# A change to a kernel

A Trainium2 kernel in raw Bass. Each change is traced through the code before it is run; then its result is given, and at the end why.

## The inputs

From the reference program:

~~~python
D_MODEL = 1024
BATCH = 1
SEQ = 256
DEPTH = 2
D_MIX = D_MODEL
HG_WIDTH = D_MIX // 2
HG_HEAD_DIM = 128
HG_HEADS = HG_WIDTH // HG_HEAD_DIM
HG_CHUNK = 64
NSA_WIDTH = D_MIX - HG_WIDTH
NSA_HEAD_DIM = 64
NSA_HEADS = NSA_WIDTH // NSA_HEAD_DIM
NSA_KV_GROUPS = 2
NSA_HPG = NSA_HEADS // NSA_KV_GROUPS
CMP_BLOCK = 32
CMP_STRIDE = 16
CMP_HIDDEN = 128
SLC_BLOCK = 64
SLC_TOPK = 16
SLC_LOCAL = 2
WINDOW = 512
Q_BLOCK = 64
N_BUCKETS = 32
MAX_DISTANCE = 128
D_FF = ((8 * D_MODEL // 3 + 255) // 256) * 256
ALPHA = (2.0 * DEPTH) ** 0.25
BETA = (8.0 * DEPTH) ** -0.25
KV_W = NSA_KV_GROUPS * NSA_HEAD_DIM
SPLIT_SIZES = (HG_WIDTH, HG_WIDTH, HG_WIDTH, HG_WIDTH, NSA_WIDTH, KV_W, KV_W, KV_W, KV_W, KV_W, KV_W, 3 * NSA_HEADS)
D_IN = sum(SPLIT_SIZES)
NEG = -1e30
BIG = 1e9
PLE_DIM = 256
Q_BLOCK_2 = 128
EPS = 1e-6
MLA_HEADS = 8
MLA_Q_RANK = 256
MLA_KV_RANK = 128
MLA_NOPE = 64
MLA_ROPE = 32
MLA_V = 64
ROPE_THETA = 10000.0
DIFF_HEADS = 4
DIFF_QK = 64
DIFF_V = 128
def setup_inputs(seed=0):
    out = dict(first_inputs(seed))
    for name, value in second_inputs(seed + 1).items():
        if name != "x":
            out[name + "_2"] = value
    return out
def setup_inputs(seed=0):
    import zlib
    import numpy as np
    out = dict(_drawn_inputs(seed))
    spreads = {}
    factors = {'hg_lb_param': 3.218,
     'hg_norm_w': 8.0,
     'cmp_pos_k': 8.0,
     'cmp_pos_v': 8.0,
     'rel_bias': 6.722,
     'g_q_lora_2': 8.0,
     'g_kv_lora_2': 7.511,
     'g_mla_q_2': 8.0,
     'g_mla_k_2': 8.0,
     'lam_q2_2': 6.424,
     'lam_k2_2': 3.379,
     'g_win_q_2': 7.715,
     'g_win_k_2': 8.0,
     'conv_b_2': 4.36,
     'g_ple_in_2': 5.563}
    for name, (base, spread) in spreads.items():
        noise = np.random.default_rng([zlib.crc32(name.encode()), seed]).standard_normal(out[name].shape)
        drawn = base * np.exp(spread * noise) if base else spread * noise
        out[name] = jnp.asarray(drawn.astype(out[name].dtype))
    for name, factor in factors.items():
        out[name] = (out[name] * factor).astype(out[name].dtype)
    return out
~~~

## The kernel

This version passes the check below. Parts that the changes do not touch are left out, as marked.

~~~python
from contextlib import ExitStack
import numpy as np
import concourse.bass as bass
from concourse import mybir
F32 = mybir.dt.float32
F32R = mybir.dt.float32r
ACT = mybir.ActivationFunctionType
ALU = mybir.AluOpType
AX = mybir.AxisListType
P = 128
S = 256
T = S // P
D = 1024
KT = D // P
FF = 2816
FT = FF // P
L = 2
HD = 4
NEG = -1e30
ALPHA = (2.0 * L) ** 0.25
# ... lines 21 to 41 left out
def ffn_order():
    order = []
    for i in range(FT):
# ... lines 45 to 47 left out
    return order + [f"down{FT - 1}"]
# ... lines 49 to 56 left out
def banks1():
# ... lines 58 to 81 left out
    work("lna0", "lna1", "lna2", "lna3", "yt0", "yt1", "yt2", "yt3", *[f"gu{i}" for i in range(FT)])
# ... lines 83 to 85 left out
def banks2():
# ... lines 87 to 116 left out
    work("yt0", "yt1", "yt2", "yt3", *[f"gu{i}" for i in range(FT)])
    out.extend([("down0", 0), ("down1", 2)])
    work("zt0", "zt1", "zt2", "zt3")
# ... lines 120 to 123 left out
class Layer:
    def __init__(self, block, reg):
        self.block, self.reg = block, reg
class Count:
    def __init__(self, sem, per_layer, before=0):
        self.sem, self.per, self.before = sem, per_layer, before
        self.seen = [0, 0]
    def __call__(self, at, n):
        base = self.before + (L * self.per[0] if at.block else 0)
        if self.per[at.block] == 0:
            return self.sem, base + n
        return self.sem, at.reg * self.per[at.block] + (base + n)
class Banks:
# ... lines 137 to 149 left out
    def bank(self, at, name):
        return self.use[at.block][name][0]
    def value(self, at, name, plus):
        bank, k = self.use[at.block][name]
        before = L * self.per[0][bank] if at.block else 0
        return at.reg * self.per[at.block][bank] + (before + k + plus)
# ... lines 156 to 159 left out
    def read(self, at, name):
        return self.free_sem[self.bank(at, name)], self.value(at, name, 2)
# ... lines 162 to 164 left out
        return self.free_sem[self.bank(at, name)], 1
PER_LAYER = dict(
    act_step=(10, 25), dve_step=(33, 86), pool_step=(0, 2),
    x_hi=(10, 20), x_ready=(4, 6), mean=(4, 0), rstd=(4, 0),
    blocks_ready=(1, 0), blocks_hi=(1, 0), blocks_lo=(1, 0), hid_bias=(1, 0), hid_ready=(1, 0),
    lb_diff=(1, 0), lb_exp=(1, 0), soft=(1, 0), sig_in=(3, 0), sig=(3, 0),
    decay_in=(9, 0), decay=(8, 0), q_decay=(8, 0), k_decay=(8, 0), pv_done=(9, 0),
    ho_squared=(1, 0), ho_rstd=(2, 0), ho_done=(1, 0), ho_hi=(1, 0), ho_lo=(1, 0),
# ... lines 173 to 179 stand in the diff
    mla_roped=(0, 1), od_squared=(0, 1), od_rstd=(0, 1), sink_in=(0, 1), sink_exp=(0, 1), o3_ready=(0, 1),
    gate_sig=(0, 8), merge_ready=(0, 8), merge_hi=(0, 8), merge_lo=(0, 8), conv_ready=(0, 22),
    ple_sig=(0, 4), ple_done=(0, 4),
)
LO = [("dve", 0, 5), ("dve", 1, 5), ("pool", 0, 2), ("dve", 2, 5), ("dve", 3, 5), ("pool", 1, 2), ("dve", 4, 5)]
CONSTS = dict(ident=(0, 128), level=(128, 448), valid=(576, 32), own_head=(608, 8), row=(616, 512))
N_CONST = 616 + 512
PARAM1 = dict(lbp=(0, 8), layer=(8, 1), gnorm=(9, 1), pos=(10, 32), w2k=(42, 64), w2v=(106, 64))
# ... lines 188 to 191 left out
N_PARAM2 = 578
def program(nc, stream, x_in, consts_in, onehot_in, rb_in, flip_in, param1_in, rows1_in,
            pos_in, freq_in, band_in, param2_in, rows2_in, pe_in, out):
    ctx = ExitStack()
    base_units = [0, L * N1]
    n_units = [N1, N2]
    total_units = L * (N1 + N2)
    with ctx:
        top = [nc.sbuf_base + (-nc.sbuf_base) % 32]
        def sb(name, shape, dtype=F32, at=None):
            size = 4 * int(np.prod(shape[1:]))
            if at is None:
                at = top[0]
                top[0] += size + (-size) % 32
            assert at + size <= nc.sbuf_usable_end, (name, at + size)
            return nc.alloc_sbuf_tensor_at(name, shape, dtype, offset=at)
        def sem(name):
            return ctx.enter_context(nc.semaphore(name))
# ... lines 210 to 217 left out
        ones = sb("ones", [P, P])
        mean_ones = sb("mean_ones", [P, P])
        eps5 = sb("eps5", [P, 1])
        eps6 = sb("eps6", [P, 1])
        stat = sb("stat", [P, 64])
        o_base = top[0]
        o_t_hi = sb("o_t_hi", [P, 12, S], F32R)
        o_t_lo = sb("o_t_lo", [P, 12, S], F32R)
# ... lines 226 to 231 stand in the diff
        bias = sb("bias", [P, NH, 384])
        bias_c = sb("bias_c", [P, T, NH, 16])
        one = 4 * D
        hgrn = top[0]
        hq = sb("hq", [P, HD, S])
        log_f = sb("log_f", [P, HD, S])
        hk = sb("hk", [P, HD, S])
        hv = sb("hv", [P, T, 512])
# ... lines 240 to 261 left out
        blocks_hi, blocks_lo = blocks_hl[:, :, :, 0, :], blocks_hl[:, :, :, 1, :]
        z = sb("z", [P, 4, 384], at=hgrn)
        p_t = sb("p_t", [P, 2, 384], at=hgrn + 2 * one)
        no = sb("no", [P, T, 512], at=hgrn + 5 * one)
        no2 = sb("no2", [P, 512], at=hgrn + 6 * one)
        junk = sb("junk", [P, D], at=hgrn + 4 * one)
        gs = sb("gs", [P, 2, S], at=hgrn + 3 * one)
        hs = sb("hs", [P, 2, S], at=hgrn + 3 * one + one // 2)
# ... lines 270 to 276 stand in the diff
        y = sb("y", [P, T, D])
        top[0] = y_at
        o3 = sb("o3", [P, T, 3 * 512])
        gl_at = top[0]
        gl = sb("gl", [P, 24, S])
        z_at = top[0]
        z2 = sb("z2", [P, 4, 512])
        sq2 = sb("sq2", [P, T, 512])
# ... lines 285 to 305 left out
        pe_t = sb("pe_t", [P, 2, S], at=dv_at)
        pe_hi = sb("pe_hi", [P, 2, S], F32R, at=dv_at + one // 2)
        pe_lo = sb("pe_lo", [P, 2, S], F32R, at=dv_at + one)
# ... lines 309 to 333 left out
        def par2(name):
            a, n = PARAM2[name]
            return param2[:, a:a + n]
        ident = const("ident")
        banks = Banks([sem(f"bank_full{b}") for b in range(8)], [sem(f"bank_free{b}") for b in range(8)],
                      [banks1(), banks2()])
# ... lines 340 to 342 left out
        before = dict(unit_begun=RING, x_ready=2, lo_dve=RING - 2, lo_pool=3)
        c = {}
        for name, per in PER_LAYER.items():
            c[name] = Count(sem(name), per, before.get(name, 0))
        unit_begun = Count(sem("unit_begun"), (N1, N2), RING)
        hi_done = Count(sem("hi_done"), (N1, N2))
        lo_dve = Count(sem("lo_dve"), (N1 // RING * 5, N2 // RING * 5), 5)
        lo_pool = Count(sem("lo_pool"), (N1 // RING * 2, N2 // RING * 2), 2)
        x_hi, x_ready = c["x_hi"], c["x_ready"]
        setup_pe, setup_dve, setup_pool = sem("setup_pe"), sem("setup_dve"), sem("setup_pool")
# ... lines 353 to 361 stand in the diff
                for g in range(2):
                    src = b[64 * g:64 * g + 64, two]
                    dst = blocks[64 * two:64 * two + 64, kv, :, 16 * g:16 * g + 15]
                    for half in range(2):
                        yield dst[:, 8 * half:8 * half + 8, :], src[:, :, half:half + 15]
        def read_p(eng, at, i):
            eng.wait_ge(*banks.full(at, f"p{i}"))
            if i >= 2:
# ... lines 370 to 377 left out
            else:
                ins = eng.activation(target, source, ACT.Copy)
# ... lines 380 to 386 left out
        def read_p2(eng, at, i):
# ... lines 388 to 393 left out
            else:
                ins = eng.activation(target, source, ACT.Copy)
            ins.then_inc(*banks.frees(at, f"p{i}"))
        def read_mt(eng, at, n):
# ... lines 398 to 402 left out
            else:
                ins = eng.activation(target, source, ACT.Copy)
# ... lines 405 to 412 left out
        class Step:
            def __init__(self, eng, count):
                self.eng, self.count, self.n = eng, count, 0
                self.block = 0
# ... lines 417 to 422 left out
            def end(self, name):
                want = PER_LAYER[name][self.at.block]
                if self.n != want:
                    print("STEPS", name, self.at.block, self.n, "table has", want)
        block = ctx.enter_context(nc.Block())
        @block.sync
        def _(sp):
            sp.dma_start(x[:], x_in.rearrange("(t p) d -> p t d", p=P)).then_inc(x_in_sem, 16)
            sp.dma_start(consts[:], consts_in).then_inc(consts_in_sem, 16)
# ... lines 432 to 437 stand in the diff
            with sp.Fori(0, (total_units + RING) // RING) as r:
                for i in range(RING):
                    engine, rank, per_round = LO[i]
                    sp.wait_ge((lo_pool if engine == "pool" else lo_dve).sem, r * per_round + (rank + 1))
                    sp.dma_start(raw[:, i, :], stream[bass.ds(r * RING + i, 1)].rearrange("a p n -> (a p) n")
                                 ).then_inc(raw_full[i], 16)
# ... lines 444 to 449 stand in the diff
            def start(self, at):
                self.at, self.next = at, RING - 1
            def prefetch(self, at):
                self.at, self.next = at, 0
                self.upto(RING - 1)
            def upto(self, end):
                for u in range(self.next, end):
                    i = u % RING
                    if self.part == "hi":
                        self.eng.wait_ge(*unit_landed(self.at, u))
                        self.eng.wait_ge(*unit_begun(self.at, u - RING + 2))
                        self.eng.activation(w_hi[:, i, :], raw[:, i, :], ACT.Copy).then_inc(hi_done.sem, 1)
                    elif LO[i][0] == self.part:
                        self.eng.wait_ge(*hi_done(self.at, u + 1))
                        self.eng.tensor_tensor(w_lo[:, i, :], raw[:, i, :], w_hi[:, i, :].bitcast(F32),
                                               ALU.subtract).then_inc(
# ... lines 466 to 469 left out
        def unit_landed(at, u):
            rounds = base_units[at.block] // RING + u // RING + 1
            return raw_full[u % RING], at.reg * (16 * (n_units[at.block] // RING)) + 16 * rounds
        @block.tensor
        def _(pe):
            def use_unit(at, u):
                pe.wait_ge(*lo_taken(at, u))
            def feature_major(at, u, target, hi, lo, kts, begin=True, w0=0, k0=0, arrive=None):
# ... lines 478 to 480 left out
                for kt in range(kts):
                    if arrive and kt % 2 == 0:
                        pe.wait_ge(*banks.read(at, f"{arrive}{kt // 2}"))
                    w = slice(w0 + kt * P, w0 + (kt + 1) * P)
# ... lines 485 to 520 left out
            def feed_forward(at, uid, hidden_hi, hidden_lo):
                for i in range(FT + 1):
                    if i < FT:
# ... lines 524 to 530 left out
                    if i >= 1:
# ... lines 532 to 536 left out
                        ends = token_major(at, uid[f"down{k}"], wide(0), hidden_hi, hidden_lo, k % 2, 1, D, k == 0, k == FT - 1)
                ends[0].then_inc(*banks.fills(at, "down0"))
                ends[1].then_inc(*banks.fills(at, "down1"))
            def first_block(at):
                uid = place(UNITS1)
                for j in range(4):
                    if j == 0:
                        pe.wait_ge(*x_ready(at, 0))
# ... lines 545 to 554 left out
                for kv in range(2):
                    for half in range(2):
                        u = uid[f"w1{'kv'[kv]}{half}"]
                        use_unit(at, u)
                        for j in range(8):
                            w = slice(j * P, (j + 1) * P)
# ... lines 561 to 680 left out
                def nsa_weigh(i):
# ... lines 682 to 689 left out
                    o = slice(h * 64, h * 64 + 64)
# ... lines 691 to 730 left out
                pe.wait_ge(*params(at))
                add_rows(at, ["lna0", "lna1", "lna2", "lna3"], 0)
                for j in range(4):
                    if j == 0:
                        pe.wait_ge(*x_ready(at, 2))
# ... lines 736 to 738 left out
            def second_block(at):
# ... lines 740 to 753 left out
                def heads_turned(name, n, slot, first, blocks_k):
                    pe.wait_ge(*banks.free(at, name))
                    pe.wait_ge(*c["head_ready"](at, n))
                    b = bank[banks.bank(at, name)]
                    for k in range(blocks_k):
                        for t in range(T):
                            mm = pe.transpose(b[:, k * S + t * P:k * S + (t + 1) * P],
                                              qn[:, slot, t, (first + k) * P:(first + k + 1) * P], ident)
# ... lines 762 to 768 stand in the diff
                    transposed(at, f"xt{j}", lambda k, t: y[:, t, (2 * j + k) * P:(2 * j + k + 1) * P])
                pe.wait_ge(*params(at))
                add_rows(at, ["gp0", "gp1"], 0, rows2)
                pe.wait_ge(*banks.free(at, "c"))
                feed([f"c{k}" for k in range(4)], x_t_hi, x_t_lo, pair_of(0, 416), 2, 416, ["c"],
                     arrive="xt")
                pe.wait_ge(*banks.free(at, "dq"))
                feed([f"dq{k}" for k in range(4)], x_t_hi, x_t_lo, pair_of(2, 512), 2, 512, ["dq"])
# ... lines 777 to 807 left out
                def scores2(i):
# ... lines 809 to 819 left out
                    if i < WIN:
                        rows_of = slice(64 * (i % 2), 64 * (i % 2) + 64)
                        q, k = dq_t[rows_of, i // 2, :], dk_t[rows_of, i // 2, :]
                    elif i < MLA:
                        rows_of = slice(64 * (h // 4), 64 * (h // 4) + 64)
# ... lines 825 to 838 left out
                def weigh2(i):
# ... lines 840 to 845 left out
                    for t in range(T):
                        for kk in range(T):
                            if i < WIN:
                                v, o = dv[:, kk, (i % 4) * P:(i % 4 + 1) * P], slice((i % 4) * P, (i % 4 + 1) * P)
                            elif i < MLA:
                                v, o = sv[:, kk, 64 * (h // 4):64 * (h // 4) + 64], slice(64 * h, 64 * h + 64)
                            else:
                                v, o = mv[:, kk, h, :], slice(64 * h, 64 * h + 64)
# ... lines 854 to 925 left out
            with pe.Fori(0, L) as l:
                first_block(Layer(0, l))
            with pe.Fori(0, L) as l:
                second_block(Layer(1, l))
        @block.scalar
        def _(act):
            step = Step(act, c["act_step"])
            split = Splitter(act, "hi")
            def load_params(at):
                act.wait_ge(*x_ready(at, 0))
                act.dma_start(param1[:], param1_in[bass.ds(at.reg, 1)].rearrange("a p n -> (a p) n")
                              ).then_inc(params_loaded.sem, 16)
                act.dma_start(rows1[:], rows1_in[bass.ds(at.reg, 1)].rearrange("a p n -> (a p) n")
                              ).then_inc(params_loaded.sem, 16)
            def round_bank(at, name, target, n):
                act.wait_ge(*banks.full(at, name))
                act.activation(target, bank[banks.bank(at, name)][:, 0:n], ACT.Copy).then_inc(x_hi.sem, 1)
            def read_bank(at, name, target, source, func=ACT.Copy):
# ... lines 944 to 954 left out
            def first_block(at):
# ... lines 956 to 961 left out
                act.wait_ge(*params(at))
                split.ahead(uid["kc"])
                act.wait_ge(*banks.full(at, "kc"))
                for n, (dst, src) in enumerate(block_copies("kc", 0)):
                    ins = act.activation(dst, src, ACT.Copy)
                ins.then_inc(*banks.frees(at, "kc"))
                split.ahead(uid["vc"])
                for h in range(4):
                    split.ahead(uid[f"hg{h}"])
                    read_bank(at, f"hg{h}", hg[:, h, :], lambda b: b[:, 0:S], ACT.Silu)
                    if h == 0:
# ... lines 973 to 975 left out
                        act.activation(blocks_hi, blocks[:], ACT.Copy).then_inc(c["blocks_hi"].sem, 1)
# ... lines 977 to 1036 left out
                for i in range(2 * NH + LAG1):
# ... lines 1038 to 1043 left out
                    if i == 2:
                        act.wait_ge(*c["ho_done"](at, 1))
                        act.activation(o_t_hi[:, 0:4, :], t1[:], ACT.Copy).then_inc(c["ho_hi"].sem, 1)
                    if i >= LAG1 and (i - LAG1) % 2 == 0:
                        read_p(act, at, i - LAG1)
                for j in range(2):
                    round_bank(at, f"nt{j}", o_t_hi[:, 4 + 2 * j:6 + 2 * j, :], 512)
                split.ahead(uid["wo7"])
# ... lines 1052 to 1058 stand in the diff
                                   ).then_inc(c["gate_silu"].sem, 1)
                    act.wait_ge(*banks.read(at, f"gu{i}"))
                    if i >= 2:
                        act.wait_ge(*unit_begun(at, uid[f"down{i - 2}"] + 2))
                    act.activation(hs_hi[:, i % 2, :], hs[:, i % 2, :], ACT.Copy).then_inc(c["h_hi"].sem, 1)
                split.ahead(N1 - 1)
# ... lines 1065 to 1078 stand in the diff
                    step(act.activation(sq2[:].rearrange("p t n -> p (t n)"), x[:, t, :], ACT.Square,
                                        accum_out=stat[:, 4 + t:5 + t]))
                    step(act.activation(stat[:, 6 + t:7 + t], stat[:, 4 + t:5 + t], ACT.Ln, bias=eps6[:],
                                        scale=1.0 / D))
                    act.activation(stat[:, 8 + t:9 + t], stat[:, 6 + t:7 + t], ACT.Exp, scale=-0.5
                                   ).then_inc(c["x_rstd"].sem, 1)
            def round_gained(at, name, target, gain, kts=2):
                act.wait_ge(*banks.full(at, name))
                for k in range(kts):
                    ins = act.activation(target[:, k, :], bank[banks.bank(at, name)][:, k * S:(k + 1) * S], ACT.Copy,
# ... lines 1089 to 1101 left out
                step(act.activation(v, v, ACT.Ln, bias=eps6[:], scale=scale))
                act.activation(v, v, ACT.Exp, scale=-0.5).then_inc(c["head_rstd"].sem, 1)
            def read_heads(at, name, target, gain):
                act.wait_ge(*banks.full(at, name))
                n = target.shape[1] * S if len(target.shape) == 3 else S
                act.activation(target, bank[banks.bank(at, name)][:, 0:n], ACT.Copy, scale=gain
                               ).then_inc(*banks.frees(at, name))
            def second_block(at):
# ... lines 1110 to 1120 stand in the diff
                for t in range(T):
                    act.wait_ge(*banks.full(at, f"pp{t}"))
                    for h in range(2):
                        ins = act.activation(e[:, t, h * 512:h * 512 + 512], bank[2 * t + h][:], ACT.Copy)
                    ins.then_inc(*banks.frees(at, f"pp{t}"))
                for j in range(4):
                    round_gained(at, f"xt{j}", x_t_hi[:, 2 * j:2 * j + 2, :],
                                 lambda k: par2("g_mix")[:, 2 * j + k:2 * j + k + 1])
# ... lines 1129 to 1133 left out
                act.activation(stat[:, 18:20], stat[:, 16:18], ACT.Exp, scale=-0.5).then_inc(c["ple_rstd"].sem, 2)
                split.ahead(uid["c3"])
                act.wait_ge(*banks.full(at, "c"))
                for t in range(T):
# ... lines 1138 to 1140 left out
                    step(act.activation(kr[:, t, :], bank[t][:, 384:416], ACT.Copy))
# ... lines 1142 to 1152 left out
                act.wait_ge(*c["gains_ready"](at, 1))
# ... lines 1154 to 1156 left out
                for t in range(T):
                    ins = act.activation(dv[:, t, :], bank[2 + t][:], ACT.Copy)
# ... lines 1159 to 1165 left out
                for t in range(T):
                    act.activation(sv[:, t, :], bank[2 + t][:, P:2 * P], ACT.Copy)
# ... lines 1168 to 1172 left out
                for h in range(2):
                    ins = act.activation(qk[:, 0, 4 * h:4 * h + 4, :].rearrange("p n d -> p (n d)"),
                                         bank[h][:, 0:384], ACT.Copy)
# ... lines 1176 to 1179 left out
                for h in range(2):
                    b = bank[h][:].rearrange("p (n two d) -> p n two d", two=2, d=64)
                    act.activation(qk[:, 0, 8 + 4 * h:12 + 4 * h, 0:64], b[:, :, 0, :], ACT.Copy)
                    ins = act.activation(mv[:, 0, 4 * h:4 * h + 4, :], b[:, :, 1, :], ACT.Copy)
                ins.then_inc(*banks.frees(at, "ukv0"))
                act.activation(qk[:, 0, 8:16, 64:96], kr[:, 0, :].unsqueeze(1).broadcast_to([P, 8, 32]), ACT.Copy
# ... lines 1186 to 1228 left out
                for m in range(8):
                    if m >= 2:
                        act.activation(gl[:, 3 * m:3 * m + 3, :], gl[:, 3 * m:3 * m + 3, :], ACT.Sigmoid
                                       ).then_inc(c["gate_sig"].sem, 1)
                    split.ahead(uid[f"br{(3 * m + 2) // 2}"])
                    act.wait_ge(*c["merge_ready"](at, m + 1))
                    act.activation(x_t_hi[:, m, :], merged[:, m % 2, :], ACT.Copy).then_inc(c["merge_hi"].sem, 1)
                split.ahead(uid["wo7"])
                act.preload_act_table_set("natural_log_exp_and_others")
                rms_stats(at, 1)
# ... lines 1239 to 1245 stand in the diff
                    act.wait_ge(*banks.read(at, f"gu{i}"))
                    if i >= 2:
                        act.wait_ge(*unit_begun(at, uid[f"down{i - 2}"] + 2))
                    act.activation(hs2_hi[:, i % 2, :], hs2[:, i % 2, :], ACT.Copy).then_inc(c["h_hi"].sem, 1)
                split.ahead(uid[f"down{FT - 1}"])
                act.preload_act_table_set("natural_log_exp_and_others")
                rms_stats(at, 2)
# ... lines 1253 to 1258 stand in the diff
                        act.wait_ge(*banks.full(at, f"pg{n // 2}"))
                    if n >= 2:
                        act.wait_ge(*c["ple_done"](at, n - 1))
                    act.activation(ple[:, n % 2, :], bank[n][:], ACT.Sigmoid).then_inc(c["ple_sig"].sem, 1)
                step.end("act_step")
            act.wait_ge(table_dve, 1)
            for t in range(T):
                ins = act.activation(dist[:, t, :], pos_f[:, 0:S], ACT.Abs, scale=-1.0, bias=pos_f[:, S + t:S + t + 1])
# ... lines 1267 to 1272 left out
            for (c0, n, first) in ((0, P, P), (P, S, 0)):
                act.dma_start(bias_r[:, :, c0:c0 + n],
                              bass.AP(rev_dram.tensor, first, [[1, P], [384, NH], [1, n]])).then_inc(bias_loaded, 16)
            act.wait_ge(setup_pool, POOL_SETUP)
            split.prefetch(Layer(0, 0))
            with act.Fori(0, L) as l:
                first_block(Layer(0, l))
            with act.Fori(0, L) as l:
                second_block(Layer(1, l))
        @block.vector
        def _(dve):
            step = Step(dve, c["dve_step"])
            split = Splitter(dve, "dve")
            def rest_of_bank(at, name, hi_count, hi, target):
                dve.wait_ge(*x_hi(at, hi_count))
                dve.tensor_tensor(target, bank[banks.bank(at, name)][:].rearrange("p (k s) -> p k s", s=S),
                                  hi.bitcast(F32), ALU.subtract).then_inc(*banks.frees(at, name))
            def layer_norm(at, which, sums, rows):
# ... lines 1291 to 1303 left out
                for t in range(T):
# ... lines 1305 to 1317 left out
                    for h in range(2):
# ... lines 1319 to 1324 left out
                        elif h == 1:
                            ins.then_inc(x_ready.sem, 1)
                dve.wait_ge(*x_ready(at, which * T + T))
                dve.nop().then_inc(*banks.frees(at, f"{rows}3"))
            def first_block(at):
# ... lines 1330 to 1334 left out
                dve.wait_ge(*params(at))
# ... lines 1336 to 1339 left out
                dve.tensor_tensor(lbc[:, 20:24], a0, m, ALU.subtract)
                dve.tensor_tensor(lbc[:, 24:28], a1, m, ALU.subtract).then_inc(c["lb_diff"].sem, 1)
# ... lines 1342 to 1350 left out
                dve.tensor_tensor(blocks_lo, blocks[:], blocks_hi.bitcast(F32), ALU.subtract
# ... lines 1352 to 1367 left out
                step(dve.tensor_tensor(lb, lb, lbc[:, 20:24], ALU.subtract))
                step(dve.tensor_scalar(lb, lb, par1("layer"), None, ALU.mult))
# ... lines 1370 to 1383 left out
                dve.scalar_tensor_tensor(log_f[:], log_f[:], 0.0, t1[:], ALU.min, ALU.subtract
# ... lines 1385 to 1419 left out
                def decays(n):
# ... lines 1421 to 1423 left out
                    if n == 0:
                        v = e.rearrange("p (h t s) -> p h t s", h=HD, t=T)
                        b = log_f[:].rearrange("p h (t s) -> p h t s", t=T)
                        dve.tensor_tensor(v[:, :, 0, :], b[:, :, 0, P - 1:P].broadcast_to([P, HD, P]), b[:, :, 0, :],
                                          ALU.subtract)
                        dve.tensor_copy(v[:, :, 1, :], b[:, :, 1, :]).then_inc(c["decay_in"].sem, 1)
                    else:
# ... lines 1431 to 1434 left out
                        dve.tensor_tensor(v[:, :, 0, :], ref, b[:, :, 0, :], ALU.subtract)
                        dve.tensor_tensor(v[:, :, 1, :], b[:, :, 1, :], ref, ALU.subtract
# ... lines 1437 to 1491 left out
                dve.tensor_tensor(zc3, zc3, mc.unsqueeze(2).broadcast_to([P, 16, 16]), ALU.subtract
# ... lines 1493 to 1509 left out
                for i in range(2 * NH + LAG1):
# ... lines 1511 to 1530 left out
                    if i == 3:
                        dve.wait_ge(*c["ho_hi"](at, 1))
                        dve.tensor_tensor(o_t_lo[:, 0:4, :], t1[:], o_t_hi[:, 0:4, :].bitcast(F32), ALU.subtract
# ... lines 1534 to 1565 left out
                    if t == 0:
                        step(ins)
                ins.then_inc(c["no_ready"].sem, 1)
                dve.nop().then_inc(*banks.frees(at, "ow"))
                for j in range(2):
                    rest_of_bank(at, f"nt{j}", 5 + j, o_t_hi[:, 4 + 2 * j:6 + 2 * j, :], o_t_lo[:, 4 + 2 * j:6 + 2 * j, :])
                split.ahead(uid["wo7"])
                layer_norm(at, 0, "mix", "lna")
# ... lines 1574 to 1579 stand in the diff
                        dve.wait_ge(*c["h_hi"](at, i - 1))
                    dve.tensor_tensor(hs[:, i % 2, :], gs[:, i % 2, :], bank[banks.bank(at, f"gu{i}")][:, S:2 * S], ALU.mult
                                      ).then_inc(*banks.frees(at, f"gu{i}"))
                    dve.wait_ge(*c["h_hi"](at, i + 1))
                    dve.tensor_tensor(hs_lo[:, i % 2, :], hs[:, i % 2, :], hs_hi[:, i % 2, :].bitcast(F32), ALU.subtract
                                      ).then_inc(c["h_lo"].sem, 1)
                split.ahead(N1 - 1)
                layer_norm(at, 1, "down", "lnb")
                step.end("dve_step")
            def rms_apply(at, which):
                for t in range(T):
                    dve.wait_ge(*c["x_rstd"](at, 2 * which + t + 1))
                    dve.tensor_scalar(y[:, t, :], x[:, t, :], stat[:, 8 + t:9 + t], None, ALU.mult
                                      ).then_inc(c["y_ready"].sem, 1)
            def rest_gained(at, name, hi_count, hi, target, gain, kts=2):
                dve.wait_ge(*x_hi(at, hi_count))
                for k in range(kts):
# ... lines 1597 to 1602 stand in the diff
                                  sq2[:, :, 0:64 * heads].rearrange("p t (h d) -> p t h d", d=64), AX.X, ALU.add
                                  ).then_inc(c["head_ms"].sem, 1)
            def head_scale(at, name, n, heads, b0, slot):
                dve.wait_ge(*c["head_rstd"](at, n))
                r = head_ms[:, 0:T * heads].rearrange("p (t h) -> p t h", t=T)
                for t in range(T):
                    ins = dve.tensor_tensor(qn[:, slot, t, 0:64 * heads].rearrange("p (h d) -> p h d", d=64),
                                            bank[b0 + t][:, 0:64 * heads].rearrange("p (h d) -> p h d", d=64),
# ... lines 1611 to 1618 left out
            def weighted(target, b0, r, heads):
                for t in range(T):
                    ins = dve.tensor_tensor(target(t).rearrange("p (h d) -> p h d", h=heads),
                                            bank[b0 + t][:].rearrange("p (h d) -> p h d", h=heads),
                                            r[:, :, t].unsqueeze(2).broadcast_to([P, heads, 512 // heads]), ALU.mult)
                return ins
            def second_block(at):
                uid = place(UNITS2)
# ... lines 1627 to 1635 stand in the diff
                                  ).then_inc(c["lam_sums"].sem, 1)
                dve.tensor_scalar(par2("g_dq"), par2("g_dq"), 0.125, None, ALU.mult)
                dve.tensor_scalar(par2("g_sq"), par2("g_sq"), 0.125, None, ALU.mult)
                dve.tensor_scalar(par2("g_do"), par2("g_do"), par2("lam_init")[:, 1:2], None, ALU.mult
                                  ).then_inc(c["gains_ready"].sem, 1)
                dve.wait_ge(*c["lam_exp"](at, 1))
                step(dve.tensor_tensor(lam[:, 2:3], lam[:, 1:2], lam[:, 0:1], ALU.subtract))
                step(dve.tensor_tensor(lam[:, 2:3], lam[:, 2:3], par2("lam_init")[:, 0:1], ALU.subtract))
# ... lines 1644 to 1647 left out
                dve.wait_ge(*c["ple_rstd"](at, 2))
# ... lines 1649 to 1671 left out
                dve.wait_ge(*c["gains_ready"](at, 1))
# ... lines 1673 to 1697 left out
                for i in range(ITEMS + 2):
# ... lines 1699 to 1726 left out
                    if i == 7:
# ... lines 1728 to 1736 left out
                        dve.tensor_tensor(x1, x1, a2, ALU.subtract)
# ... lines 1738 to 1793 left out
                for m in range(8):
# ... lines 1795 to 1810 left out
                    dve.tensor_tensor(x_t_lo[:, m, :], v, x_t_hi[:, m, :].bitcast(F32), ALU.subtract
                                      ).then_inc(c["merge_lo"].sem, 1)
                split.ahead(uid["wo7"])
                def add_to_x(name, which):
                    for t in range(T):
                        dve.wait_ge(*banks.full(at, f"{name}{t}"))
                        for h in range(2):
                            v = x[:, t, h * 512:h * 512 + 512]
                            ins = dve.tensor_tensor(v, v, bank[2 * t + h][:], ALU.add)
                        ins.then_inc(x_ready.sem, 1)
                        dve.wait_ge(*x_ready(at, 2 * which + t + 1))
                        dve.nop().then_inc(*banks.frees(at, f"{name}{t}"))
                add_to_x("wo", 0)
                rms_apply(at, 1)
                for j in range(4):
# ... lines 1826 to 1831 stand in the diff
                        dve.wait_ge(*c["gate_silu"](at, i - 1))
                    g, v, w = bank[banks.bank(at, f"gu{i}")][:, 0:S], cv[:, i % 2, :], par2("conv")[:, 3 * i:3 * i + 3]
                    step(dve.tensor_scalar(v, g, w[:, 1:2], par2("conv_b")[:, i:i + 1], ALU.mult, ALU.add))
                    step(dve.scalar_tensor_tensor(v[:, 1:S], g[:, 0:S - 1], w[:, 0:1], v[:, 1:S], ALU.mult, ALU.add))
                    dve.scalar_tensor_tensor(v[:, 0:S - 1], g[:, 1:S], w[:, 2:3], v[:, 0:S - 1], ALU.mult, ALU.add
                                             ).then_inc(c["conv_ready"].sem, 1)
                    dve.wait_ge(*c["gate_silu"](at, i + 1))
                    if i >= 2:
# ... lines 1840 to 1843 left out
                    dve.tensor_tensor(hs2_lo[:, i % 2, :], hs2[:, i % 2, :], hs2_hi[:, i % 2, :].bitcast(F32), ALU.subtract
                                      ).then_inc(c["h_lo"].sem, 1)
                split.ahead(uid[f"down{FT - 1}"])
# ... lines 1847 to 1852 left out
                for n in range(4):
# ... lines 1854 to 1860 left out
                    if h:
                        dve.wait_ge(*c["ple_done"](at, n + 1))
                        dve.nop().then_inc(x_ready.sem, 1)
# ... lines 1864 to 1900 left out
            with dve.Fori(0, L) as l:
                first_block(Layer(0, l))
            with dve.Fori(0, L) as l:
                second_block(Layer(1, l))
        @block.gpsimd
        def _(pool):
# ... lines 1907 to 1964 left out
            pool.nop().then_inc(x_ready.sem, 2)
            split.prefetch(Layer(0, 0))
            with pool.Fori(0, L) as l:
                first_block(Layer(0, l))
            with pool.Fori(0, L) as l:
                second_block(Layer(1, l))
def columns(w):
    k, n = w.shape
    return w.reshape(k // P, P, n // P, P).transpose(2, 1, 0, 3).reshape(n // P, P, k)
def rows(w, kts):
    k, n = w.shape
    tiles = w.reshape(k // P, P, n)
    out = []
    for i in range(0, k // P, kts):
        part = tiles[i:i + kts]
        part = part.transpose(1, 0, 2).reshape(P, -1)
        out.append(np.concatenate([part, np.zeros((P, UNIT - part.shape[1]), np.float32)], axis=1))
    return np.stack(out)
def ffn_units(gate, up, down):
    g, u, d = columns(gate), columns(up), rows(down, 1)
    parts = []
    for i in range(FT):
# ... lines 1987 to 1989 left out
    return np.stack(parts + [d[FT - 1]])
def stream_first(a, l):
# ... lines 1992 to 1995 left out
    parts = [columns(kc), columns(vc), columns(g),
             a["cmp_w1_k"][l].reshape(2, 8, P, P).transpose(0, 2, 1, 3).reshape(2, P, UNIT),
             a["cmp_w1_v"][l].reshape(2, 8, P, P).transpose(0, 2, 1, 3).reshape(2, P, UNIT),
             columns(f), columns(q), rows(v, 2), columns(nq[:, pair]), columns(ks), columns(kw), rows(np.concatenate([vs, vw, gt], axis=1), 3),
             rows(a["w_out"][l], 1), ffn_units(a["w_ffn_gate"][l], a["w_ffn_up"][l], a["w_ffn_down"][l])]
    out = np.concatenate(parts)
    assert out.shape[0] == N1, out.shape
    return out
def stream_second(a, l):
# ... lines 2005 to 2007 left out
    by_tile = columns(gl).reshape(3, 8, P, UNIT).transpose(1, 0, 2, 3).reshape(24, P, UNIT)
    branch = np.stack([columns(a["w_branch_2"][l, b]) for b in range(3)], axis=1)
    branch = branch.reshape(12, 2, P, 512).transpose(0, 2, 1, 3).reshape(12, P, UNIT)
# ... lines 2011 to 2013 left out
    out = np.concatenate(parts)
    assert out.shape[0] == N2, out.shape
    return out
def params_second(a):
    def tiles(name, n):
        return a[name].reshape(L, n, P).transpose(0, 2, 1)
    def twice(name):
        return np.concatenate([a[name]] * 2, axis=1)[:, :, None]
    def everywhere(v):
        return np.broadcast_to(v[:, None, :], (L, P, v.shape[1]))
    conv = a["conv_w_2"].reshape(L, 3, FT, P).transpose(0, 3, 2, 1).reshape(L, P, 3 * FT)
    lam_init = np.array([0.8 - 0.6 * np.exp(-0.3 * l) for l in range(L)])
    parts = [tiles("g_mix_2", 8), tiles("g_ffn_2", 8), tiles("g_ple_in_2", 8), tiles("g_q_lora_2", 2),
             tiles("g_kv_lora_2", 1), twice("g_diff_q_2"), twice("g_diff_k_2"), twice("g_win_q_2"), twice("g_win_k_2"),
             a["g_diff_out_2"][:, :, None], conv, tiles("conv_b_2", FT), everywhere(a["g_mla_q_2"]),
             everywhere(a["g_mla_k_2"]), everywhere(a["win_sink_2"]), everywhere(a["lam_q1_2"]), everywhere(a["lam_q2_2"]),
             everywhere(a["lam_k1_2"]), everywhere(a["lam_k2_2"]),
# ... lines 2031 to 2037 stand in the diff
    return np.where(dist < 16, dist, np.minimum(large, 31))
def shape_constants():
    c = np.zeros((P, N_CONST), np.float32)
    p = np.arange(P)
    c[:, 0:P] = np.eye(P)
    for n, s in enumerate(LEVELS):
        t = p[(p // s) % 2 == 1]
        c[:, 128 + 64 * n:192 + 64 * n] = ((p[:, None] // (2 * s) == t[None, :] // (2 * s))
                                           & ((p[:, None] // s) % 2 == 0))
# ... lines 2047 to 2052 left out
    onehot = np.zeros((33, 384), np.float32)
# ... lines 2054 to 2057 left out
def kernel(**inputs):
# ... lines 2059 to 2062 left out
    stream = np.concatenate([stream_first(a, l) for l in range(L)] + [stream_second(a, l) for l in range(L)]
                            + [np.zeros((RING, P, UNIT), np.float32)])
    lbp = a["hg_lb_param"].reshape(L, HD, P).transpose(2, 0, 1).reshape(P, L * HD)
    cmp_pos = np.concatenate([a[f"cmp_pos_{kv}"].reshape(L, 16, P).transpose(0, 2, 1) for kv in "kv"], axis=2)
    param1 = np.concatenate([np.stack([lbp] * L), np.stack([np.full((P, 1), float(l), np.float32) for l in range(L)]),
                             a["hg_norm_w"].reshape(L, P, 1), cmp_pos, a["cmp_w2_k"], a["cmp_w2_v"]], axis=2)
    rows1 = np.stack([a["ln1_g"], a["ln1_b"], a["ln2_g"], a["ln2_b"]], axis=1)
    rb = np.concatenate([a["rel_bias"], np.full((1, 8), NEG, np.float32)])
    positions = a["positions_2"].reshape(S)
    pos = np.concatenate([np.broadcast_to(positions, (P, S)), positions.reshape(T, P).T], axis=1)
# ... lines 2073 to 2083 stand in the diff
        arrays[name] = np.ascontiguousarray(arrays[name])
        args.append(nc.dram_tensor(f"{name}", arrays[name].shape,
                                   mybir.dt.int32 if name == "positions" else F32, kind="ExternalInput").ap())
    args.append(nc.dram_tensor("y_out", (S, D), F32, kind="ExternalOutput").ap())
    program(nc, *args)
    r = run_bass_kernel_spmd(nc, [arrays], core_ids=[0])
    return r.results[0]["y_out"].reshape(1, S, D)
~~~

## The check

Each version is built for the chip and then run in the instruction-level simulator with its race detector on. The run must end, and the outputs must be finite and agree with the reference within bounds. A version can fail by a data race, a semaphore race, a deadlock, NaN or inf, wrong values, a read of memory that it has not written, or a refusal by the build. The simulator fills memory that was never written with NaN and refuses most reads of bytes that still belong to an earlier tile. The race detector takes semaphore waits and drains, with what follows from them, as order. Queue order serves between TensorE's matmuls and transposes, except in the row-tile case below; on another engine it does not order a compute instruction's write after an earlier compute instruction's read, whatever the distance. It also counts as data races, when nothing orders them, two engines on one PSUM bank and 32-partition quadrant, reads included; two matmuls from different row tiles of one tiling mode into one bank and quadrant; and two Pool instructions in which different Q7 cores both read or both write the same 16 partitions, the cores being counted from each operand's start partition. A wait on an engine's compute instruction covers its earlier compute instructions. Most reads of SBUF or PSUM bytes last written under another tensor's name are refused, padding included.

## Change 1, to the kernel above

~~~diff
--- before.py
+++ after.py
@@ -173,7 +173,7 @@
     gate_exp=(1, 0), zc_ready=(1, 0), pc_exp=(1, 0), pc_ready=(1, 0),
     z_ready=(16, 24), p_ready=(16, 24), p_used=(14, 20), no_ready=(1, 0),
     gate_silu=(22, 22), h_hi=(22, 22), h_lo=(22, 22),
-    pe_rounded=(0, 1), pe_split=(0, 1), ple_rstd=(0, 2), gains_ready=(0, 1), lam_sums=(0, 1), lam_exp=(0, 1),
+    pe_rounded=(1, 1), pe_split=(1, 1), ple_rstd=(0, 2), gains_ready=(0, 1), lam_sums=(0, 1), lam_exp=(0, 1),
     x_rstd=(0, 6), y_ready=(0, 6), c_rstd=(0, 1), cn_ready=(0, 1),
     head_sq=(0, 4), head_ms=(0, 4), head_rstd=(0, 4), head_ready=(0, 4),
     qk_act=(0, 1), qk_dve=(0, 1), mla_squared=(0, 2), mla_ms=(0, 2), mla_rstd=(0, 2), mla_scaled=(0, 2),
@@ -226,6 +226,7 @@
         dist = sb("dist", [P, T, S])
         dist_w = sb("dist_w", [P, T, S])
         rope_cs = sb("rope_cs", [P, T, 2, ROPE])
+        param2 = sb("param2", [P, N_PARAM2])
         arena = top[0]
         param1 = sb("param1", [P, N_PARAM1])
         rows1 = sb("rows1", [4, D])
@@ -270,7 +271,6 @@
         hs_hi = sb("hs_hi", [P, 2, S], F32R, at=hgrn + 7 * one)
         hs_lo = sb("hs_lo", [P, 2, S], F32R, at=hgrn + 7 * one + one // 2)
         top[0] = arena
-        param2 = sb("param2", [P, N_PARAM2])
         rows2 = sb("rows2", [4, D])
         e = sb("e", [P, T, D])
         y_at = top[0]
@@ -353,9 +353,11 @@
         pos_loaded, table_dve, table_act = sem("positions_loaded"), sem("table_dve"), sem("table_act")
         POOL_SETUP = 6
         LAST_X = 2 + L * 4 + L * 6
-        params_loaded = Count(sem("params_loaded"), (32, 48))
+        params_loaded = Count(sem("params_loaded"), (32, 16))
+        params2_loaded = Count(sem("params2_loaded"), (0, 16), 16)
+        embedding_loaded = Count(sem("embedding_loaded"), (16, 16))
         def params(at):
-            return params_loaded(at, (32, 48)[at.block])
+            return params_loaded(at, (32, 16)[at.block])
         def block_copies(name, kv):
             b = bank[dict(banks1())[name]][:, 0:S].rearrange("p (n j two) -> p two j n", two=2, j=8)
             for two in range(2):
@@ -432,6 +434,7 @@
             sp.dma_start(onehot[:], onehot_in).then_inc(small_in, 16)
             sp.dma_start(rb[:], rb_in).then_inc(small_in, 16)
             sp.dma_start(flip[:], flip_in).then_inc(small_in, 16)
+            sp.dma_start(param2[:], param2_in[0]).then_inc(params2_loaded.sem, 16)
             sp.dma_start(pos_i[:], pos_in).then_inc(pos_loaded, 16)
             sp.dma_start(freq[:], freq_in).then_inc(pos_loaded, 16)
             sp.dma_start(dist_w[:], band_in).then_inc(pos_loaded, 16)
@@ -444,6 +447,7 @@
             sp.wait_ge(x_ready.sem, LAST_X)
             sp.dma_start(out.rearrange("(t p) d -> p t d", p=P), x[:]).then_inc(stored, 16)
             sp.wait_ge(stored, 16)
+            sp.wait_ge(params2_loaded.sem, 16 + 16 * L)
         class Splitter:
             def __init__(self, eng, part):
                 self.eng, self.part = eng, part
@@ -762,7 +766,7 @@
                     mm.then_inc(*banks.fills(at, name))
                 pe.wait_ge(*banks.free(at, "pp0"))
                 pe.wait_ge(*banks.free(at, "pp1"))
-                pe.wait_ge(*c["pe_split"](at, 1))
+                pe.wait_ge(*c["pe_split"](at, 0))
                 feed(["pp0", "pp1"], pe_hi, pe_lo, wide(0), 1, D, ["pp0", "pp1"])
                 pe.wait_ge(*c["y_ready"](at, 2))
                 for j in range(4):
@@ -1052,7 +1056,10 @@
                 norm_stats(at, 0)
                 for j in range(4):
                     round_bank(at, f"yt{j}", x_t_hi[:, 2 * j:2 * j + 2, :], 512)
+                load_embedding(at, slice(0, 1))
                 for i in range(FT):
+                    if i == FT // 2:
+                        round_embedding(at)
                     split.ahead(uid[f"up{i}"])
                     act.wait_ge(*banks.full(at, f"gu{i}"))
                     act.activation(gs[:, i % 2, :], bank[banks.bank(at, f"gu{i}")][:, 0:S], ACT.Silu
@@ -1065,14 +1072,13 @@
                 act.preload_act_table_set("natural_log_exp_and_others")
                 norm_stats(at, 1)
                 step.end("act_step")
-            def load_params2(at):
-                act.wait_ge(*x_ready(at, 0))
-                act.dma_start(pe_t[:], pe_in[bass.ds(at.reg, 1)].rearrange("a p k s -> (a p) k s")
-                              ).then_inc(params_loaded.sem, 16)
-                act.dma_start(param2[:], param2_in[bass.ds(at.reg, 1)].rearrange("a p n -> (a p) n")
-                              ).then_inc(params_loaded.sem, 16)
-                act.dma_start(rows2[:], rows2_in[bass.ds(at.reg, 1)].rearrange("a p n -> (a p) n")
-                              ).then_inc(params_loaded.sem, 16)
+            def load_embedding(at, layer):
+                act.wait_ge(*x_ready(at, 2))
+                act.dma_start(pe_t[:], pe_in[layer].rearrange("a p k s -> (a p) k s")
+                              ).then_inc(embedding_loaded.sem, 16)
+            def round_embedding(at):
+                act.wait_ge(*embedding_loaded(at, 16))
+                act.activation(pe_hi[:], pe_t[:], ACT.Copy).then_inc(c["pe_rounded"].sem, 1)
             def rms_stats(at, which):
                 for t in range(T):
                     act.wait_ge(*x_ready(at, 2 * which - 1 + t))
@@ -1110,11 +1116,12 @@
                 uid = place(UNITS2)
                 split.start(at)
                 step.start(at)
-                load_params2(at)
+                act.wait_ge(*x_ready(at, 0))
+                act.dma_start(rows2[:], rows2_in[bass.ds(at.reg, 1)].rearrange("a p n -> (a p) n")
+                              ).then_inc(params_loaded.sem, 16)
                 act.preload_act_table_set("natural_log_exp_and_others")
                 rms_stats(at, 0)
-                act.wait_ge(*params(at))
-                act.activation(pe_hi[:], pe_t[:], ACT.Copy).then_inc(c["pe_rounded"].sem, 1)
+                act.wait_ge(*params2_loaded(at, 0))
                 act.wait_ge(*c["lam_sums"](at, 1))
                 act.activation(lam[:, 0:2], lam[:, 0:2], ACT.Exp).then_inc(c["lam_exp"].sem, 1)
                 split.ahead(uid["pp1"])
@@ -1239,7 +1246,10 @@
                 for j in range(4):
                     round_gained(at, f"yt{j}", x_t_hi[:, 2 * j:2 * j + 2, :],
                                  lambda k: par2("g_ffn")[:, 2 * j + k:2 * j + k + 1])
+                load_embedding(at, bass.ds(at.reg + 1, 1))
                 for i in range(FT):
+                    if i == FT // 2:
+                        round_embedding(at)
                     split.ahead(uid[f"up{i}"])
                     act.wait_ge(*c["conv_ready"](at, i + 1))
                     act.activation(gs2[:, i % 2, :], cv[:, i % 2, :], ACT.Gelu_apprx_tanh).then_inc(c["gate_silu"].sem, 1)
@@ -1253,6 +1263,9 @@
                 for j in range(4):
                     round_gained(at, f"zt{j}", x_t_hi[:, 2 * j:2 * j + 2, :],
                                  lambda k: par2("g_ple_in")[:, 2 * j + k:2 * j + k + 1])
+                act.wait_ge(*banks.read(at, "zt3"))
+                act.dma_start(param2[:], param2_in[bass.ds(at.reg + 1, 1)].rearrange("a p n -> (a p) n")
+                              ).then_inc(params2_loaded.sem, 16)
                 split.ahead(N2 - 1)
                 for n in range(4):
                     if n % 2 == 0:
@@ -1574,6 +1587,8 @@
                 for j in range(4):
                     rest_of_bank(at, f"yt{j}", 7 + j, x_t_hi[:, 2 * j:2 * j + 2, :], x_t_lo[:, 2 * j:2 * j + 2, :])
                 for i in range(FT):
+                    if i == FT // 2:
+                        rest_of_embedding(at)
                     split.ahead(uid[f"up{i}"])
                     dve.wait_ge(*c["gate_silu"](at, i + 1))
                     if i >= 2:
@@ -1597,6 +1612,9 @@
                     ins = dve.scalar_tensor_tensor(target[:, k, :], bank[banks.bank(at, name)][:, k * S:(k + 1) * S],
                                                    gain(k), hi[:, k, :].bitcast(F32), ALU.mult, ALU.subtract)
                 ins.then_inc(*banks.frees(at, name))
+            def rest_of_embedding(at):
+                dve.wait_ge(*c["pe_rounded"](at, 1))
+                dve.tensor_tensor(pe_lo[:], pe_t[:], pe_hi[:].bitcast(F32), ALU.subtract).then_inc(c["pe_split"].sem, 1)
             def head_means(at, n, heads):
                 dve.wait_ge(*c["head_sq"](at, n))
                 dve.tensor_reduce(head_ms[:, 0:T * heads].rearrange("p (t h) -> p t h", t=T),
@@ -1627,9 +1645,7 @@
                 split.start(at)
                 step.start(at)
                 rms_apply(at, 0)
-                dve.wait_ge(*params(at))
-                dve.wait_ge(*c["pe_rounded"](at, 1))
-                dve.tensor_tensor(pe_lo[:], pe_t[:], pe_hi[:].bitcast(F32), ALU.subtract).then_inc(c["pe_split"].sem, 1)
+                dve.wait_ge(*params2_loaded(at, 0))
                 products = rot[:, 0, 0:128]
                 step(dve.tensor_tensor(products, par2("lam_q"), par2("lam_k"), ALU.mult))
                 dve.tensor_reduce(lam[:, 0:2], products.rearrange("p (a d) -> p a d", a=2), AX.X, ALU.add
@@ -1826,6 +1842,8 @@
                     rest_gained(at, f"yt{j}", 13 + j, x_t_hi[:, 2 * j:2 * j + 2, :], x_t_lo[:, 2 * j:2 * j + 2, :],
                                 lambda k: par2("g_ffn")[:, 2 * j + k:2 * j + k + 1])
                 for i in range(FT):
+                    if i == FT // 2:
+                        rest_of_embedding(at)
                     split.ahead(uid[f"up{i}"])
                     dve.wait_ge(*banks.full(at, f"gu{i}"))
                     if i >= 2:
@@ -2031,7 +2049,7 @@
              everywhere(np.stack([lam_init, 1 - lam_init], axis=1).astype(np.float32))]
     out = np.concatenate(parts, axis=2)
     assert out.shape[2] == N_PARAM2, out.shape
-    return out
+    return np.concatenate([out, np.zeros((1, P, N_PARAM2), np.float32)])
 def bucket_of(dist):
     n = np.maximum(dist, 1).astype(np.float32)
     large = 16 + (np.log(n / 16) / np.log(np.float32(8.0)) * 16).astype(np.int32)
@@ -2073,11 +2091,12 @@
     theta = np.float32(10000.0) ** (-np.arange(ROPE, dtype=np.float32) / np.float32(ROPE))
     token, key = np.arange(S).reshape(T, P).T[:, :, None], np.arange(S)
     band = np.where(np.abs(key - token) <= 128, 0.0, 1e30).astype(np.float32)
+    pe = a["p_2"][:, 0].transpose(0, 2, 1).reshape(L, 2, P, S).transpose(0, 2, 1, 3)
     rows2 = np.concatenate([a["g_ple_2"][:, None], np.zeros((L, 3, D), np.float32)], axis=1)
     arrays = dict(stream=stream, x_in=a["x"][0], consts=consts, onehot=onehot, rb=rb,
                   flip=np.eye(P, dtype=np.float32)[::-1], param1=param1, rows1=rows1, positions=pos,
                   freq=np.broadcast_to(theta, (P, ROPE)), band=band, param2=params_second(a), rows2=rows2,
-                  pe=a["p_2"][:, 0].transpose(0, 2, 1).reshape(L, 2, P, S).transpose(0, 2, 1, 3))
+                  pe=np.concatenate([pe, np.zeros((1, P, 2, S), np.float32)]))
     nc = bacc.Bacc("TRN2", target_bir_lowering=False, num_devices=1, dynamic_dma_scratch_size=1024)
     args = []
     for name in arrays:
~~~

### Trace

1. The hunks, in order.
- PER_LAYER: `pe_rounded` and `pe_split` become (1, 1).
- SBUF: `param2` ([P, 578], 2312 bytes, 2336 with padding) moves from the second block's arena to just before `arena`.
- Counts: `params_loaded` (32, 16); new `params2_loaded` (0, 16) with before=16; new `embedding_loaded` (16, 16).
- sync: loads `param2_in[0]` at the start and waits for `16 + 16 * L` at the end.
- PE: waits for `pe_split(at, 0)` before pp.
- scalar, block 1: `load_embedding` before the FFN loop, `round_embedding` at i = 11.
- scalar: `load_params2` is removed; block 2 loads only `rows2` and waits for `params2_loaded(at, 0)`.
- scalar, block 2: embedding of `at.reg + 1` around the FFN, and a `param2` reload after zt3.
- vector: `rest_of_embedding` at i = 11 of both FFN loops; the old waits at the start of block 2 are replaced.
- Host: one zero layer appended to `param2` and to `pe`.

2. Layout. The second block's `top[0] = arena` used to hold `param2` first; now `arena` is 2336 higher and `rows2` stands first. Absolute addresses of `rows2`, `e`, `y` and later buffers are unchanged. Only the first block's arena rises by 2336 bytes. Its printed part ends at arena + 704 + 4096 + 12288 + 1024 + 8 * 4096 = arena + 50880. The second block's printed part reaches arena + 4096 + 8192 + 12288 + 24576 + 8192 + 4096 = arena + 61440 at the end of `sq2`. No space problem shows; the full total cannot be formed.

3. `param2` first use. Nothing shares its new bytes. The sync DMA raises `params2_loaded` to 16. Block 2 has base 16 + L * 0 = 16 and `at.reg * 16 + 16`, so layer 0 waits for 16 and layer 1 for 32. Scalar waits before `round_gained` for xt, and vector before `par2("lam_q")`. Both visible readers are covered.

4. `param2` reload. Can it overtake a reader? The DMA is preceded by `act.wait_ge(*banks.read(at, "zt3"))`. That value is reached by vector's `rest_gained` for zt3, which itself waits for scalar's `x_hi`. So the earlier gain reads of both engines are finished, scalar's own included, which its queue order alone would not guarantee. Earlier conv, sink and lambda uses are before the zt work. PE takes rows for gp from `rows2`. The in-place scaling of `g_dq`, `g_sq` and `g_do` is overwritten by fresh values, so layer 1 does not scale twice. The `rows2` gain is not touched by this DMA.

5. Reload counts and indices. Layer 0 reads row 1 and brings the count to 32; layer 1 reads row 2 and brings it to 48. The array has L + 1 = 3 rows, so row 2 exists. The final sync wait is 16 + 32 = 48, reachable. Increments to one semaphore do not mix: scalar passed 16 before issuing the next load, and 32 before the one after. Vector has also passed its wait when it frees zt3. The Trainium skill's DMA page warns about two DMAs in flight on one semaphore; here each is awaited in full first.

6. `params_loaded`. Block 1 raises it to 32, then 64. Block 2 has base 64: layer 0 waits for 80, layer 1 for 96, with one 16 each from `rows2`. PE still executes `pe.wait_ge(*params(at))` before `add_rows` for gp. The `rows2` DMA waits for `x_ready(at, 0)`, after the previous norm or ple stage, so old readers of `rows1` and `rows2` are done.

7. `embedding_loaded`. Block 1 waits for 16 and 32. Block 2 has base 32: `at.reg * 16 + 32 + 16` gives 48 and 64. Loads: two of `slice(0, 1)` in block 1, then rows 1 and 2 in block 2. Each wait has its DMA earlier in scalar's program. Every load is awaited before the next, so no mixed increments.

8. `pe_rounded` and `pe_split`. Rounded targets are 1, 2 in block 1 and 3, 4 in block 2. PE's `pe_split(at, 0)` is 2 in layer 0 of block 2 and 3 in layer 1. The increment to 2 comes from block 1 layer 1, holding embedding row 0; the increment to 3 comes from block 2 layer 0, holding row 1. The values are the wanted ones. The fourth, zero embedding is never consumed.

9. Can the two loops block each other? At i = 10 vector waits for `h_hi` 11, which scalar gives after `banks.read(gu10)`. At i = 11 scalar first rounds the embedding, needing only its DMA; vector then passes `pe_rounded`. In block 2 vector waits for `pe_rounded` before making `conv_ready` 12, but scalar waits for `conv_ready` only after rounding. No cycle. First trip i = 0 and last trip i = 21 are unchanged. The late-defined helpers exist before the `Fori` bodies call them.

10. Write-after-read on the embedding buffers. `load_embedding` waits for `x_ready(at, 2)`: in block 1 the first norm over both tokens, in block 2 both wo adds. These follow PE's attention reads of the `dv` region and the previous `rest_of_embedding`, vector itself raising `x_ready`. The old `pe_hi`/`pe_lo` were read by pp; scalar waited for pp's bank full and vector's later work follows the same PE results. Vector reads `pe_t` after `pe_rounded`, itself after the DMA wait.

11. Do the longer lives collide? `pe_t` is at `dv_at`, `pe_hi` at `dv_at + 2048`, `pe_lo` at `dv_at + 4096`. `pe_hi` and `pe_lo` must now survive the second half of each FFN, the norms, zt, the ple stage and the start of block 2. In block 1, `gs`, `hs`, `hs_hi`, `hs_lo` and `junk` lie within arena + 30400 to arena + 50880. If `dv_at` follows `sq2` it is at or above arena + 61440, clear of these. The lines giving `dv_at`, `cv`, `gs2`, `hs2` and `ple` are left out, so this cannot be settled; no printed placement shows an overlap.

12. Start of block 2. `sq2` and `y` writes used to run beside the `pe_t` load, but `pe_hi`/`pe_lo` came later. By printed size `y` spans arena + 12288 to arena + 20480 and `sq2` ends at arena + 61440. `rot` was already written while `pe_hi`/`pe_lo` awaited PE in the old order. Removal of vector's `pe_rounded` wait leaves `rms_apply`'s `x_rstd` waits, which cover scalar's squares and everything before them, so `products` and `lam` writes stay ordered.

13. PE's earlier pp start. It still waits for both pp banks to be free, and `y_ready(at, 2)` still guards the transposes. Scalar writes `e` only after its `rms_stats`, hence after the previous `x_ready`. Operands are ordinary: F32R rounding by activation, subtract in SBUF, plain DMAs from the scalar and sync queues.

14. Weighing. Counts, indices, reload order and progress all close. The riskiest access is the in-place `param2` reload, closed by `act.wait_ge(*banks.read(at, "zt3"))`. The residual risk is the unseen placement of the embedding buffers against the FFN and ple buffers, which would give a refused read or race. The forecast is a pass.

Verdict before the run: it passes the check (chance of passing: 76 in 100).

### Result

The version passed the check.

## Why change 1 passed

A near version failed with a semaphore race:

~~~text
SemaphoreRace: Activation (I-8535) waits for semaphore $212 embedding_loaded >= 1, which can be met part-way through Activation (I-8303) (incremented it to 16): on hardware the wait may pass before all of it has landed.
~~~

From that version to this one:

~~~diff
--- before.py
+++ after.py
@@ -1078,5 +1078,5 @@
                               ).then_inc(embedding_loaded.sem, 16)
             def round_embedding(at):
-                act.wait_ge(*embedding_loaded(at, 1))
+                act.wait_ge(*embedding_loaded(at, 16))
                 act.activation(pe_hi[:], pe_t[:], ACT.Copy).then_inc(c["pe_rounded"].sem, 1)
             def rms_stats(at, which):
~~~

The embedding load could most easily have broken at its completion wait. `load_embedding` starts a DMA from the scalar queue with `.then_inc(embedding_loaded.sem, 16)`. Half an FFN later, `round_embedding` reads `pe_t`.

The line that keeps it right is `act.wait_ge(*embedding_loaded(at, 16))`. With `Count(sem("embedding_loaded"), (16, 16))` the targets are 16 and 32 in block 1, then 48 and 64 in block 2. These are exactly the totals after each load. Each load is awaited in full before the next is issued, so one load cannot fill another's count.

The near version passed 1 instead, giving 1, 17, 33 and 49. Its message names the first: `embedding_loaded >= 1`, which can be met part-way through I-8303, whose increment reaches 16. I-8535 is the waiting Activation instruction. Eleven FFN trips between issue and wait give time but no order.

The rule is in the message and in the Trainium skill's page on DMA: up to 16 engines finish independently, and only the full 16 means that all data landed. The page measured 25–44 % of a destination still stale after `sem ≥ 1` with 16 engines. What the near version would do on a chip was not run.

The trace in hindsight. The forecast was right. Step 7 decided the place that the near version broke: it recomputed the waits as 16, 32, 48 and 64 and found each load awaited before the next. Step 14 ranked the `param2` reload as riskier; that order also holds, through `banks.read(at, "zt3")`. Step 11 rested on left-out placements (`dv_at`, `cv`, `gs2`, `hs2`, `ple`). The pass settles for the simulator that nothing clobbers the embedding buffers during their longer life, and that the layout fits.

To carry over. When a DMA load is moved far ahead of its reader onto its own semaphore, recount every wait as the running total of full 16s, across both loops, and check that each load is awaited in full before the next. Work placed between issue and wait does not make a smaller count safe.
